# A change to a kernel

A Trainium2 kernel in raw Bass. Each change is traced through the code before it is run; then its result is given, and at the end why.

## The inputs

From the reference program:

~~~python
D_MODEL = 1024
BATCH = 1
SEQ = 1024
DEPTH = 1
DEC_BATCH = 8
DEC_SEQ = 8
PAST_LEN = 1024
PAGE_SIZE = 128
D_MIX = D_MODEL
HEAD_DIM = 64
H_GLA = (3 * D_MIX) // (8 * HEAD_DIM)
GLA_DK = HEAD_DIM // 2
GLA_DV = HEAD_DIM
GLA_LR = 16
GLA_GATE_NORM = 16.0
GLA_CHUNK = 64
GLA_W = H_GLA * GLA_DV
POOL_WIDTH = D_MIX // 4
POOL_WINDOWS = (2, 4, 8, 16)
POOL_GROUP = POOL_WIDTH // 4
POOL_HIST = 16 - 1
H_FOX = (3 * D_MIX) // (8 * HEAD_DIM)
FOX_W = H_FOX * HEAD_DIM
Q_BLOCK = 128
N_META = 16
EPS = 1e-6
SPLIT_SIZES = (H_GLA * GLA_DK, H_GLA * GLA_DK, GLA_W, GLA_LR, GLA_W,
               POOL_WIDTH, POOL_WIDTH,
               FOX_W, FOX_W, FOX_W, H_FOX, FOX_W)
D_IN = sum(SPLIT_SIZES)
SPLIT_IDX = tuple(sum(SPLIT_SIZES[:i + 1]) for i in range(len(SPLIT_SIZES) - 1))
kernel_name = "hymba_gla_pool_fox_step"
_drawn_inputs = setup_inputs
def setup_inputs(seed: int = 0) -> dict:
    key = jax.random.key(seed)
    ks = jax.random.split(key, 24)
    n_pages = PAST_LEN // PAGE_SIZE
    n_used = DEC_BATCH * n_pages
    n_phys = (n_used * 5) // 4
    nrm = jax.random.normal
    page_table = jax.random.permutation(ks[0], n_phys)[:n_used].reshape(DEC_BATCH, n_pages).astype(jnp.int32)
    fox_bias_base = jnp.linspace(1.0, 4.0, H_FOX)[None, :]
    return {
        "x_prompt": nrm(ks[1], (BATCH, SEQ, D_MODEL), jnp.float32),
        "x_sample": nrm(ks[2], (DEC_BATCH, DEC_SEQ, D_MODEL), jnp.float32),
        "cache_fox_k": nrm(ks[3], (DEPTH, n_phys, PAGE_SIZE, H_FOX, HEAD_DIM), jnp.float32),
        "cache_fox_v": nrm(ks[4], (DEPTH, n_phys, PAGE_SIZE, H_FOX, HEAD_DIM), jnp.float32),
        "cache_fox_logf": jax.nn.log_sigmoid(2.0 + 0.5 * nrm(ks[5], (DEPTH, n_phys, PAGE_SIZE, H_FOX), jnp.float32)),
        "state_gla": 0.5 * nrm(ks[6], (DEPTH, DEC_BATCH, H_GLA, GLA_DK, GLA_DV), jnp.float32),
        "state_pool": nrm(ks[7], (DEPTH, DEC_BATCH, POOL_HIST, POOL_WIDTH), jnp.float32),
        "page_table": page_table,
        "meta_tokens": nrm(ks[8], (N_META, D_MODEL), jnp.float32),
        "norm_pre": 1.0 + 0.05 * nrm(ks[9], (DEPTH, D_MODEL), jnp.float32),
        "norm_post": 1.0 + 0.05 * nrm(ks[10], (DEPTH, D_MODEL), jnp.float32),
        "w_in": nrm(ks[11], (DEPTH, D_MODEL, D_IN), jnp.float32) * D_MODEL ** -0.5,
        "gla_w_up": nrm(ks[12], (DEPTH, GLA_LR, H_GLA * GLA_DK), jnp.float32) * GLA_LR ** -0.5,
        "gla_b_gate": 0.1 * nrm(ks[13], (DEPTH, H_GLA * GLA_DK), jnp.float32),
        "gla_norm": 1.0 + 0.05 * nrm(ks[14], (DEPTH, GLA_DV), jnp.float32),
        "pool_w": nrm(ks[15], (DEPTH, 4, POOL_GROUP, POOL_GROUP), jnp.float32) * POOL_GROUP ** -0.5,
        "pool_scale": 1.0 + 0.1 * nrm(ks[16], (DEPTH, POOL_WIDTH), jnp.float32),
        "fox_b_f": fox_bias_base + 0.3 * nrm(ks[17], (DEPTH, H_FOX), jnp.float32),
        "w_out": nrm(ks[18], (DEPTH, D_MIX, D_MODEL), jnp.float32) * D_MIX ** -0.5,
    }
def setup_inputs(seed=0):
    import zlib
    import numpy as np
    out = dict(_drawn_inputs(seed))
    spreads = {}
    factors = {'cache_fox_logf': 3.956}
    for name, (base, spread) in spreads.items():
        noise = np.random.default_rng([zlib.crc32(name.encode()), seed]).standard_normal(out[name].shape)
        drawn = base * np.exp(spread * noise) if base else spread * noise
        out[name] = __import__('jax').numpy.asarray(drawn.astype(out[name].dtype))
    for name, factor in factors.items():
        out[name] = (out[name] * factor).astype(out[name].dtype)
    return out
~~~

## The kernel

This version passes the check below. Parts that the changes do not touch are left out, as marked.

~~~python
from contextlib import ExitStack
import concourse.bass as bass
from concourse import mybir
F32 = mybir.dt.float32
F32R = mybir.dt.float32r
BF16 = mybir.dt.bfloat16
I32 = mybir.dt.int32
ALU = mybir.AluOpType
ACT = mybir.ActivationFunctionType
AX = mybir.AxisListType
P = 128
D = 1024
KT = D // P
SEQ, NMETA = 1024, 16
NB, TS = 8, 8
LP = NMETA + SEQ
NS = NB * TS
NT = LP + NS
TH = NT // 3
NTILE = SEQ // P
# ... lines 21 to 23 left out
PAGE, NPAGE = 128, 8
PAST = PAGE * NPAGE
HIST = 15
CH = 64
# ... lines 28 to 46 left out
C_FK, C_FV, C_GG, C_PG, C_FG = 9, 14, 17, 20, 22
# ... lines 48 to 50 left out
GBLOCKS = [(NMETA + P * j, P) for j in range(NTILE)] + [(LP, NS), (0, NMETA)]
PIECES = [(NMETA, SLOT), (NMETA + SLOT, SLOT), (NMETA + 2 * SLOT, NT - NMETA - 2 * SLOT)]
def side_jobs():
# ... lines 54 to 61 left out
    for j in range(NTILE):
        if j:
            gla += [("out", j - 1)]
        gla += [("scores", j), ("state", 2 * j + 1), ("state", 2 * j + 2)]
# ... lines 66 to 72 left out
STEPS = {1: (1, 10), 4: (2, 24), 5: (17, 24), 6: (14, 24), 8: (12, 24), 13: (8, 20), 14: (12, 24), 16: (6, 24)}
# ... lines 74 to 80 left out
P1_UNITS = [(j, c) for j in range(NTILE) for c in range(len(p1_chunks(j)))]
P2_UNITS = [(half, b) for half in range(2) for b in range(5 if half == 0 else 9)]
SAMPLE_THIRDS = [(0, 344), (344, 688), (688, 1024)]
def p2_shape(half, b):
    lo = NMETA + HALF * half
# ... lines 86 to 104 stand in the diff
        c0, c1 = p1_chunks(j)[c]
        return (c1 - c0) / 600 + 0.1
    for j, c in P1_UNITS:
        steps.append(([("S", ("P1", 0, j, c))], p1_cost(j, c), 0.0))
# ... lines 109 to 151 stand in the diff
        behind_samples += given == len(samples)
        if behind_samples > WO_BEHIND and k < KT:
            order.append(("W", k))
            if k:
                order.append(("X", k - 1))
            k += 1
        elif k == KT and n == len(steps) - 5:
            order.append(("X", KT - 1))
            order.append(("Y", ("proj", PROJ[0])))
        elif n == len(steps) - 2:
            order.append(("Y", ("proj", PROJ[1])))
    assert given == len(samples) and k == KT
    order.append(("V", behind))
    for n, t in enumerate(PROJ):
        if n >= 2:
            order.append(("Y", ("proj", t)))
        if n:
            order.append(("E", ("proj", PROJ[n - 1])))
        order.append(("S", ("proj", t)))
        if n == 0:
            order.append(("R", ("sum", 2, 1)))
    return order + [("E", ("proj", PROJ[-1]))]
# ... lines 174 to 176 left out
RING = [k for c in range(NCHUNK) for k in SIDE[c]] + [k for t, k in PLAN if t == "R"]
RI = {k: i for i, k in enumerate(RING)}
NSIDE = sum(len(SIDE[c]) for c in range(NCHUNK))
SUSERS = [k for t, k in PLAN if t == "S"]
SF = {k: i for i, k in enumerate(SUSERS)}
def slot_of(user):
    return SF[user] % 2
P1S = [k for k in SUSERS if k[0] == "P1"]
P2S = [k[1:] for k in SUSERS if k[0] == "P2"]
P2I = {k: i for i, k in enumerate(P2S)}
FULL2 = [k for k in P2S if k[2] > 0]
def adds_upto(p, half, b):
    return sum(k[2] > 0 for k in P2S[:P2I[p, half, b] + 1])
def build(nc, a, o):
    with ExitStack() as ctx:
        def sb(name, shape, dt=F32):
            return ctx.enter_context(nc.sbuf_tensor(name, shape, dt))
        def sem(name):
            return ctx.enter_context(nc.semaphore(name))
        YF = sb("YF", [P, 14 * NT])
# ... lines 197 to 199 left out
        VR = sb("VR", [P, 10, 384])
        ident = sb("ident", [P, P])
        identb = sb("identb", [P, P], BF16)
        causal = sb("causal", [P, CH])
        causal_s = sb("causal_s", [NS, NS])
        same_seq = sb("same_seq", [NS, NB])
        page_before = sb("page_before", [NS, NS])
        mask_T = sb("mask_T", [P, P], BF16)
        sel = sb("sel", [P, P], BF16)
        ones_k = sb("ones_k", [P, HD])
        nf_col = sb("nf_col", [P, 9, H])
        pmax = sb("pmax", [P, NTILE, 2, 3])
# ... lines 212 to 217 stand in the diff
        pool_w = sb("pool_w", [P, 2, P])
        small = sb("small", [P, 44])
        gpre = small[:, 0:8]
        bgate = small[:, 8:10]
# ... lines 222 to 224 left out
        one = small[:, 14:15]
# ... lines 226 to 232 left out
        ebend = sb("ebend", [P, 2, 25])
        gstate = sb("gstate", [P, 3, 2, DV])
        logf_t = sb("logf_t", [P, 9, H])
        f_sum = sb("f_sum", [H, NS])
        f_last = sb("f_last", [H, NB])
        q_odd = sb("q_odd", [P, H * P])
        ptab = sb("ptab", [1, NB * NPAGE], I32)
        pidx = sb("pidx", [NB * NPAGE, 1], I32)
        PS = ctx.enter_context(nc.psum_tensor("PS", [P, 8, 512], F32))
# ... lines 242 to 248 left out
        _, kpage, pagesB, kT, sprob, q_diag, sprobT0, junk, n3, PT, acc, m3, rec = stage(
# ... lines 250 to 254 left out
        wol_a, _, yh0, yl0, yh1, yl1, xres, zout, woh, wol_b, gpost = stage(
# ... lines 256 to 260 left out
        _, wuh, wul, _, low_h, low_l = stage(
            ("pad_c", [P, 2 * NT], F32), ("wuh", [P, GW], F32R), ("wul", [P, GW], F32R),
            ("pad_d", [P, 2 * NT - 2 * GW], F32), ("low_h", [P, NT], F32R), ("low_l", [P, NT], F32R))
        wo_raw_a, _, wo_raw_b = stage(("wo_raw_a", [P, 6, D], F32), ("pad_b", [P, 6 * NT + 8 * D], F32),
# ... lines 265 to 306 left out
        d_hist, d_idx, d_lf, d_ptab = sem("d_hist"), sem("d_idx"), sem("d_lf"), sem("d_ptab")
        d_nf, d_fl, d_s0 = sem("d_nf"), sem("d_fl"), sem("d_s0")
        d_out = sem("d_out")
        d_pool_out, d_state_out, d_k_out = sem("d_pool_out"), sem("d_state_out"), sem("d_k_out")
        d_k, d_v = [sem(f"d_k{g}") for g in range(NPAGE)], [sem("d_v0"), sem("d_v1")]
        d_nfs, d_nfp, d_nfq = sem("d_nfs"), sem("d_nfp"), sem("d_nfq")
        d_bias = [sem("d_bias0"), sem("d_bias1")]
        d_wo = [sem(f"d_wo{k}") for k in range(KT)]
        d_post, d_xres, d_y = sem("d_post"), sem("d_xres"), sem("d_y")
        consts_set, pool_step = sem("consts_set"), sem("pool_step")
        wz = sem("wz")
        sq_done, rms_done, xs_done = sem("sq_done"), sem("rms_done"), sem("xs_done")
        xt_full, xhi_done, xlo_done = sem("xt_full"), sem("xhi_done"), sem("xlo_done")
        wg_done, whi_done, wlo_done = sem("wg_done"), sem("whi_done"), sem("wlo_done")
        low_high = sem("low_high")
        wup_zero, d_wup, wup_sel, wup_high, wup_low = (
            sem("wup_zero"), sem("d_wup"), sem("wup_sel"), sem("wup_high"), sem("wup_low"))
        in_full = sem("in_full")
# ... lines 325 to 359 left out
        def ring_take(pe, key):
            n, free, before = place(key)
            if before:
                pe.wait_ge(free, before)
# ... lines 364 to 371 left out
        def drained(eng, key):
            _, free, before = place(key)
            eng.wait_ge(free, before + 1)
# ... lines 375 to 385 left out
        def s_head(user, i):
            return PS[:, 2 * slot_of(user) + i, :]
        def s_taken(pe, user):
            if SF[user] < 2:
                return
            last = SUSERS[SF[user] - 2]
            if last[0] == "P1":
                pe.wait_ge(p1_done, P1S.index(last) + 1)
            elif last[0] == "P2":
                pe.wait_ge(exp_done, 2 * P2I[last[1:]] + 2)
            else:
                s_emptied(pe, last)
# ... lines 398 to 401 left out
        def head_rows(h):
            return slice(DK * (h % 4), DK * (h % 4) + DK)
        def group_rows(h):
            return slice(0, P) if h < 4 else slice(0, 64)
# ... lines 406 to 416 left out
        def acc_add(eng, unit, i, done):
            p, half, b = unit
            q0, n, w = p2_shape(half, b)
            lo = NMETA + HALF * half
            at = q0 - lo
            eng.wait_ge(exp_done, 2 * P2I[unit] + i + 1)
            eng.wait_ge(pv_done, P2I[p, half, 0] + 1)
            before = adds_upto(*unit) - 1
            if before:
                eng.wait_ge(done, before)
            mine = acc[0:w, half, i, at:at + n]
            eng.tensor_tensor(mine, mine, pt_buffer(unit)[0:w, i, 0:n], ALU.add).then_inc(done, 1)
# ... lines 429 to 432 left out
        def x_halves(i):
            t = XORDER[i]
            for half in range(2):
                ks = slice(4 * half, 4 * half + 4)
                src = PS[:, (6, 1)[i % 2] + half, :].rearrange("p (k t) -> p k t", t=P)
                yield 2 * i + half + 1, [(src[:, :, r0:r1], (slice(0, P), ks, slice(col, col + r1 - r0)))
# ... lines 439 to 452 left out
        for c in range(NCHUNK):
            W_COUNT.append((W_COUNT[c - 2] if c >= 2 else 0) + 16 * len(CHUNKS[c]))
        @block.sync
        def _(sp):
# ... lines 457 to 553 left out
            def store_rows(which, src, t, done):
                dp, ds = (o["fox_" + which + x].rearrange("z b t h d -> (z b t) (h d)") for x in "ps")
                if t < NTILE:
                    sp.dma_start(dp[P * t:P * t + P], src[:, t, :]).then_inc(done, 16)
                else:
                    sp.dma_start(dp[P * t:LP], src[0:NMETA, t, :]).then_inc(done, 16)
                    sp.dma_start(ds, src[NMETA:NMETA + NS, t, :]).then_inc(done, 16)
# ... lines 561 to 571 left out
            for b in range(NB):
                u = b % 2
                for g in range(NPAGE):
                    if b:
                        sp.wait_ge(ring_full, RI[("page_kT", b - 1, g // 4, 2)] + 1)
# ... lines 577 to 581 left out
                if b >= 2:
                    sp.wait_ge(ring_full, RI[("s_probsT", b - 2, 1)] + 1)
# ... lines 584 to 588 left out
            drained(sp, ("s_attend", NB - 1))
# ... lines 590 to 593 left out
            drained(sp, ("rows", 2))
            sp.dma_start(gpost[:, :], a["norm_post"][0:1, :].to_broadcast([P, D])).then_inc(d_post, 16)
            for n, t in enumerate(PROJ):
                m = P if t < NTILE else NS
                rows = slice(P * t, P * t + P)
                x, y = ((a["x_prompt"][0, rows], o["y_p"][0, rows]) if t < NTILE else
# ... lines 600 to 603 left out
                for half in range(2):
                    cols = slice(D // 2 * half, D // 2 * half + D // 2)
# ... lines 606 to 613 left out
        def _(pool):
            g = pool
            n = [0]
            def link(ins):
                n[0] += 1
                ins.then_inc(pool_step, 1)
                g.wait_ge(pool_step, n[0])
            link(g.memset(wr[:, 0, :, LR + H:32], 0.0))
            g.memset(eps[:, :], EPS).then_inc(wz, 1)
            g.memset(w_up, 0.0).then_inc(wup_zero, 1)
            def keep(ap, pattern, base, mult, fill=0.0, op=ALU.is_ge, last=False):
                ins = g.affine_select(out=ap, in_=ap, compare_op=op, fill=fill, base=base, pattern=pattern,
                                      channel_multiplier=mult)
                if last:
# ... lines 628 to 633 stand in the diff
            for m in (ident, identb):
                link(g.memset(m[:, :], 0.0))
                keep(m[:, :], [[-1, P]], 0, 1, 1.0, ALU.not_equal, last=m is identb)
            g.wait_ge(d_idx, 16)
            g.indirect_dma_start(QK[0:NS, 3, 0:PAGE * H], None,
# ... lines 639 to 641 left out
            for i in range(4):
                r = slice(64 * (i % 2), 64 * (i % 2) + 64)
# ... lines 644 to 650 left out
            g.memset(ones_row, 1.0).then_inc(consts_set, 1)
# ... lines 652 to 660 left out
            keep(causal[0:CH, :], [[1, CH]], 0, -1, last=True)
# ... lines 662 to 669 left out
            for r in (slice(0, 64), slice(64, P)):
                link(g.memset(block_mean[r, r], 1.0 / DV))
            g.memset(pmax[:, :, :, :], -3e38).then_inc(pmax_low, 1)
            link(g.memset(ones_k[:, :], 1.0))
            link(g.memset(sel[:, :], 0.0))
            link(g.memset(sel[0:3, :], 1.0))
            link(g.memset(sel[64:67, :], 1.0))
            link(g.memset(mask_T[:, :], 0.0))
# ... lines 678 to 683 stand in the diff
            pq = pick_q[:, :].rearrange("p (h i q) -> p h i q", i=4, q=TS)[:, :, 0:2, :]
            keep(pq, [[0, 3], [0, 2], [1, TS]], 0, -1, 1.0, ALU.not_equal, last=True)
            for c in range(3, NCHUNK):
                w_low(g, c)
            g.wait_ge(in_full, NCHUNK)
# ... lines 689 to 691 left out
            def load_values(b, i):
                u = b % 2
                if b >= 2 and i == 0:
                    drained(g, ("s_attend", b - 2))
# ... lines 696 to 710 left out
            for kind, key in PLAN:
                if kind == "L":
                    load_values(*key)
                elif kind == "N" and key < 2:
                    g.wait_ge(p1_done, (key + 1) * len(P1_UNITS))
# ... lines 716 to 724 left out
        def _(act):
            n = [0]
            def link(ins):
                n[0] += 1
                ins.then_inc(act_step, 1)
                act.wait_ge(act_step, n[0])
# ... lines 731 to 751 left out
            def lf_high(t):
                cols = slice(TH * t, TH * t + TH)
# ... lines 754 to 789 left out
            def drain(key):
                kind = key[0]
                if kind == "gate":
                    _, g, t = key
# ... lines 794 to 819 left out
                elif kind == "pool":
                    _, i, q = key
# ... lines 822 to 848 left out
                elif kind == "meansq":
                    _, i, q = key
# ... lines 851 to 861 left out
            def store(c):
                src = chunk_psum(c)
                done = in_free[c % 2]
# ... lines 865 to 867 left out
                elif C_PV <= c < C_PV + 2:
# ... lines 869 to 873 left out
                    act.activation(thirds(pv), src, ACT.Copy).then_inc(done, 1)
# ... lines 875 to 877 left out
                elif C_FK <= c < C_FK + 3:
                    act.wait_ge(in_full, c + 1)
                    act.activation(thirds(QK[:, c - C_FK, :]), src, ACT.Copy).then_inc(done, 1)
                elif c in C_FQ:
# ... lines 882 to 884 left out
                    act.activation(thirds(QK[:, 3 + C_FQ.index(c), :]), src, ACT.Copy, scale=HD ** -0.5).then_inc(done, 1)
# ... lines 886 to 891 left out
                elif C_FV <= c < C_FV + 3:
# ... lines 893 to 896 left out
                    act.activation(thirds(Y[:, 5 + c - C_FV, :]), src, ACT.Copy).then_inc(done, 1)
# ... lines 898 to 940 left out
            def softmax_exp(user):
                if user[0] == "P2":
                    unit = user[1:]
                    p, half, b = unit
                    _, n_, w = p2_shape(half, b)
                    s_ready(act, user)
                    if b == 0:
                        if p:
                            act.wait_ge(ring_full, RI[("sum", p - 1, half)] + 1)
# ... lines 950 to 967 left out
            def wo_high(k):
                if k == 0:
                    drained(act, ("s_attend", NB - 1))
                act.wait_ge(d_wo[k], 16)
                act.activation(woh[:, k, :], wo_raw[k], ACT.Copy).then_inc(wohi_done, 1)
            def y_high(n_):
# ... lines 974 to 977 left out
                else:
                    drained(act, ("s_outT", NB - 1))
# ... lines 980 to 982 left out
            for kind, key in PLAN:
# ... lines 984 to 993 left out
                elif key[0] == "page_kT":
                    _, b, i, p = key
# ... lines 996 to 1002 left out
                elif key[0] == "s_probsT":
                    _, b, part = key
# ... lines 1005 to 1015 left out
        def _(dve):
            n = [0]
            def link(ins):
                n[0] += 1
                ins.then_inc(dve_step, 1)
                dve.wait_ge(dve_step, n[0])
# ... lines 1022 to 1076 left out
            dve.wait_ge(consts_set, 1)
# ... lines 1078 to 1082 left out
            def split_heads(j):
                c0, m = GBLOCKS[j]
                if j >= 2:
                    dve.wait_ge(ring_full, RI[("out", j - 2)] + 1)
                for g, r, n_ in ((0, P, 4), (1, 64, 2)):
                    ins = dve.tensor_tensor(q_heads[j % 2][0:r, 4 * g:4 * g + n_, 0:m],
                                            E[0:r, g, c0:c0 + m][:, None, :].to_broadcast([r, n_, m]),
                                            head_of[0:r, 0:n_, None].to_broadcast([r, n_, m]), ALU.mult)
                ins.then_inc(qheads_done, 1)
            def drain(key):
# ... lines 1093 to 1120 left out
                elif kind == "scores":
                    j = key[1]
                    src = ring_ready(dve, key)
                    for i in range(2):
                        r = slice(CH * i, CH * i + CH)
# ... lines 1126 to 1140 left out
                elif kind == "sample_q":
# ... lines 1142 to 1145 left out
                    for j in range(2):
                        cols = slice(32 * j, 32 * j + 32)
# ... lines 1148 to 1154 left out
                elif kind == "sample_state":
# ... lines 1156 to 1161 left out
                    part = gstate_s[:, j]
                    dve.tensor_tensor(part, part, src[:, 0:H * DV].rearrange("p (h v) -> p h v", h=H),
                                      ALU.add).then_inc(freed(key), 1)
            def store(c):
                src = chunk_psum(c)
                done = in_free[c % 2]
                if c == C_LF:
                    lf_rest(2)
                elif C_GV <= c < C_GV + 3:
                    dve.wait_ge(in_full, c + 1)
                    dve.tensor_copy(thirds(Y[:, c - C_GV, :]), src).then_inc(done, 1)
                elif c == C_GKA:
# ... lines 1174 to 1176 left out
                    dve.tensor_tensor(thirds(E[:, 4, :]), thirds(E[:, 4, :]), src, ALU.mult).then_inc(done, 1)
                elif c == C_GQA:
                    dve.wait_ge(in_full, c + 1)
                    dve.scalar_tensor_tensor(out=thirds(E[:, 0, :]), in0=src, scalar=DK ** -0.5,
                                             in1=thirds(E[:, 0, :]), op0=ALU.mult, op1=ALU.mult).then_inc(done, 1)
                elif c == C_QKB:
# ... lines 1183 to 1187 left out
                    dve.scalar_tensor_tensor(out=thirds(E[0:64, 1, :]), in0=src[0:64], scalar=DK ** -0.5,
                                             in1=thirds(E[0:64, 1, :]), op0=ALU.mult, op1=ALU.mult).then_inc(done, 1)
# ... lines 1190 to 1199 left out
                elif c in GATES:
                    g = gtmp[GATES.index(c) % 2]
                    dve.wait_ge(gexp_done, GATES.index(c) + 1)
                    if c < C_FG:
# ... lines 1204 to 1207 left out
                        for t in range(3):
                            c0, c1 = max(TH * t, NMETA), TH * t + TH
                            yt = Y[:, c - C_GG, c0:c1]
                            ins = dve.tensor_tensor(yt, yt, src[:, t, c0 - TH * t:], ALU.mult)
# ... lines 1212 to 1216 left out
                    ins.then_inc(done, 1)
# ... lines 1218 to 1221 left out
            def pool_windows(i):
# ... lines 1223 to 1229 left out
                for v, pa, pb_, lead, n_ in ((pv, psA, psB, 1, LP), (hx[i], hA, hB, 2, HX)):
                    cut = (lambda x, r, s0, s1, ld=lead: x[r, s0:s1] if ld == 1 else x[r, :, s0:s1])
                    views.append((v, pa, pb_, n_, cut))
# ... lines 1233 to 1238 left out
                every, low, high = slice(0, P), slice(0, 64), slice(64, P)
                add("a", "v", every, 1)
                if i == 0:
                    add("b", "a", high, 2)
                    ends = ((low, "a", 2), (high, "b", 4))
                else:
# ... lines 1245 to 1247 left out
                    ends = ((low, "a", 8), (high, "b", 16))
                for r, which, w in ends:
# ... lines 1250 to 1257 left out
            def extra(c):
# ... lines 1259 to 1262 left out
                if c == 2:
# ... lines 1264 to 1267 left out
                    dve.wait_ge(consts_set, 2)
# ... lines 1269 to 1279 left out
                if c == 3:
                    dve.wait_ge(e_done, 2)
                    for g, r in ((0, P), (1, 64)):
                        for s, e_, c0, c1, w in ((0, NMETA, 0, 1, NMETA), (NMETA, LP, 1, 17, CH), (LP, NT, 17, 25, TS)):
                            b = E[0:r, 4 + g, s:e_].rearrange("p (c t) -> p c t", t=w)
                            ins = dve.tensor_tensor(b, ebend[0:r, g, c0:c1, None].to_broadcast([r, c1 - c0, w]), b,
# ... lines 1286 to 1291 left out
                if c == 4:
                    dve.wait_ge(consts_set, 3)
                    dve.tensor_scalar(ftmp[:, 0:LP], fcum[:, 0:LP], -1.0, None, ALU.mult).then_inc(negF_done, 1)
                if c == C_PV:
                    dve.wait_ge(consts_set, 4)
                if c in (C_PV, C_PV + 1):
                    pool_windows(c - C_PV)
                if c == C_PV + 1:
                    dve.wait_ge(d_fl, 16)
                    fs = f_sum[:, :].rearrange("h (b t) -> h b t", t=TS)
                    dve.tensor_tensor(fs, f_last[:, :, None].to_broadcast([H, NB, TS]), fs, ALU.subtract
                                      ).then_inc(fnew_done, 1)
                if c == 13:
                    dve.wait_ge(orstd_done, 3)
                    for i in range(3):
                        y = Y[:, i, NMETA:NT]
                        dve.scalar_tensor_tensor(out=y, in0=y, scalar=gnorm[:, 0:1], in1=E[:, 3 + i, NMETA:NT],
                                                 op0=ALU.mult, op1=ALU.mult).then_inc(o_normed, 1)
                    dve.wait_ge(o_normed, 3)
            for c in range(1, NCHUNK + 1):
# ... lines 1312 to 1317 left out
            def sample_queries():
                dve.wait_ge(qdiag_zero, 1)
                chunk_stored(dve, C_FQ[2])
                for p_ in range(3):
                    for i in range(2):
                        r = slice(64 * i, 64 * i + 64)
# ... lines 1324 to 1326 left out
            def row_max(user):
                _, p, j, c = user
                c0, c1 = p1_chunks(j)[c]
# ... lines 1330 to 1336 left out
                for i in range(2):
                    ins = dve.tensor_tensor_reduce(junk[:, n_ % 2, i, 0:c1 - c0], s_head(user, i)[:, 0:c1 - c0], nf_row[i][:, c0:c1],
                                                   1.0, -3e38, ALU.add, ALU.max, pmax[:, j, i, c:c + 1])
                ins.then_inc(p1_done, 1)
            def split_max(p):
                dve.wait_ge(n3_zero, 1)
                dve.wait_ge(p1_done, (p + 1) * len(P1_UNITS))
                if p:
                    drained(dve, ("rows", p - 1))
# ... lines 1346 to 1355 left out
            def finish(user):
# ... lines 1357 to 1364 left out
                for n_half, cols in enumerate((slice(0, D // 2), slice(D // 2, D))):
# ... lines 1366 to 1376 left out
            for kind, key in PLAN:
                if kind == "E":
                    finish(key)
                elif kind == "S" and key[0] == "P1":
                    row_max(key)
                elif kind == "N":
# ... lines 1383 to 1394 left out
                if kind != "R":
                    continue
                if key[0] == "sum":
                    _, p, half = key
# ... lines 1399 to 1404 left out
                elif key == ("page_kT", 0, 0, 0):
                    sample_queries()
                elif key[0] == "s_scores":
                    _, b, i = key
                    u = b % 2
                    c0, c1 = SAMPLE_THIRDS[i]
                    if i == 2:
                        c1 += TS
# ... lines 1413 to 1415 left out
                    dve.tensor_tensor_reduce(sprob[:, u, c0:c1], src[0:96, 0:c1 - c0], sprob[:, u, c0:c1], 1.0, -3e38,
                                             ALU.add, ALU.max, smax[:, u, i:i + 1]).then_inc(freed(key), 1)
                    if i == 2:
                        for k in range(3):
                            drained(dve, ("s_scores", b, k))
                        dve.tensor_reduce(nmax[0:96, u:u + 1], smax[:, u, :], AX.X, ALU.max, negate=True
                                          ).then_inc(smax_done, 1)
                elif key[0] == "s_attend":
# ... lines 1424 to 1430 left out
                elif key[0] == "s_outT":
                    src = ring_ready(dve, key)
                    c0 = LP + TS * key[1]
                    for i in range(2):
                        r = slice(64 * i, 64 * i + 64)
                        y = Y[r, 5:8, c0:c0 + TS]
# ... lines 1437 to 1440 left out
        def _(pe):
            pe.wait_ge(consts_set, 1)
# ... lines 1443 to 1462 left out
            def low_rank(t):
                cols = slice(TH * t, TH * t + TH)
                for k in range(KT):
                    both = (PS[0:64, 0, 0:TH], wh[:, 0, k, 0:64], xh[:, k, cols])
                    rest = (PS[0:32, 0, 0:TH], wh[:, 0, k, 0:32], xl[:, k, cols])
                    if k:
                        pe.matmul(*rest, start=False, stop=False)
                    ins = pe.matmul(*both, start=(k == 0), stop=(k == KT - 1))
                    if k == 0:
                        pe.matmul(*rest, start=False, stop=False)
                ins.then_inc(in_full if t == 2 else lf_full, 1)
            def first_chunks():
                rows_at = {(0, 3): 6, (0, 7): 7}
                for t in range(3):
# ... lines 1477 to 1488 left out
                    cols = slice(TH * t, TH * t + TH)
# ... lines 1490 to 1498 left out
            def project_in(c):
# ... lines 1500 to 1503 left out
                first, last = STEPS.get(c - 1, (3, 3 * KT))
                given = 0
                for t in range(3):
                    cols = slice(TH * t, TH * t + TH)
                    m = chunk_width(c)
                    out = PS[0:m, 3 * (c % 2) + t, 0:TH]
                    for k in range(KT):
# ... lines 1511 to 1517 left out
                        upto = len(jobs) * (min(max(step, first), last) - first) // (last - first)
                        for key in jobs[given:upto]:
                            side(key)
                        given = upto
            def side(key):
                kind = key[0]
                out = ring_take(pe, key)
                if kind == "gate":
                    _, g, t = key
# ... lines 1527 to 1530 left out
                    cols = slice(TH * t, TH * t + TH)
# ... lines 1532 to 1538 left out
                elif kind == "page_prefix":
                    pe.wait_ge(page_scanned, H)
                    pe.wait_ge(consts_set, 3)
# ... lines 1542 to 1547 left out
                elif kind == "v_rows":
                    b = key[1]
                    col, m = GBLOCKS[b]
                    if b == 0:
                        pe.wait_ge(consts_set, 4)
# ... lines 1553 to 1566 left out
                elif kind == "pool":
                    _, i, q = key
# ... lines 1569 to 1583 left out
                elif kind == "state":
# ... lines 1585 to 1591 left out
                    rows = slice(r0, r0 + m)
                    kd = kd_meta if c == 0 else kd_rows[rows, b, :]
                    for h in range(H):
                        ins = pe.matmul(out[head_rows(h), DV * (h // 4):DV * (h // 4) + DV],
                                        kd[:, DK * h:DK * h + DK], VR[rows, b, DV * h:DV * h + DV],
                                        start=True, stop=True)
                elif kind == "scores":
                    j = key[1]
                    pe.wait_ge(qheads_done, j + 1)
                    for h in range(H):
                        r = group_rows(h)
                        for i in range(2):
                            c0 = NMETA + P * j + CH * i
                            ins = pe.matmul(out[CH * i:CH * i + CH, CH * h:CH * h + CH], E[r, 2 + h // 4, c0:c0 + CH],
                                            q_heads[j % 2][r, h, CH * i:CH * i + CH], start=True, stop=True)
                elif kind == "out":
                    j = key[1]
                    drained(pe, ("scores", j))
# ... lines 1610 to 1655 left out
                elif kind == "meansq":
                    _, i, q = key
# ... lines 1658 to 1660 left out
                elif kind in ("k_rows", "fv_rows"):
                    t = key[1]
                    src = QK if kind == "k_rows" else Y[:, 5:8, :]
                    last = C_FK if kind == "k_rows" else C_FV
                    if t == 0:
                        chunk_stored(pe, last + 1)
                        chunk_stored(pe, last + 2)
# ... lines 1668 to 1676 left out
            def page_kT(key):
                _, b, i, p = key
# ... lines 1679 to 1684 left out
            def sample_scores(key):
                _, b, i = key
                c0, c1 = SAMPLE_THIRDS[i]
                for n_ in range(c0 // 512, (c1 - 1) // 512 + 1):
                    for p_ in range(3):
                        drained(pe, ("page_kT", b, n_, p_))
                out = ring_take(pe, key)
                pe.wait_ge(qdiag_done, 1)
                for p_ in range(3):
                    ins = pe.matmul(out[32 * p_:32 * p_ + 32, 0:c1 - c0], q_diag[:, p_, b, :],
                                    kT[:, b % 2, p_, c0:c1], start=True, stop=True)
                if i == 2:
                    at = slice(c1 - c0, c1 - c0 + TS)
# ... lines 1698 to 1702 left out
            def sample_probsT(key):
                _, b, part = key
# ... lines 1705 to 1707 left out
                for g in range(4):
                    c0 = PAGE * (4 * part + g)
                    ins = pe.transpose(out[:, 96 * g:96 * g + 96], sprob[:, u, c0:c0 + PAGE], ident[0:96, 0:96])
                if part:
                    ins = pe.transpose(out[0:TS, 384:480], sprob[:, u, PAST:PAST + TS], ident[0:96, 0:96])
                ins.then_inc(ring_full, 1)
            def sample_attend(key):
                b = key[1]
                u = b % 2
                drained(pe, ("s_probsT", b, 0))
                drained(pe, ("s_probsT", b, 1))
                out = ring_take(pe, key)
                pe.wait_ge(d_v[u], 16 * (NPAGE + 1) * (b // 2 + 1))
                for g in range(NPAGE + 1):
                    for p_ in range(3):
                        cols, qs = slice(P * p_, P * p_ + P), slice(32 * p_, 32 * p_ + 32)
                        v = v_pages[u][:, g, cols] if g < NPAGE else v_new[:, u, cols]
                        pt = sprobT[u][:, g, qs] if g < NPAGE else sprobT[u][0:TS, g, qs]
                        ins = pe.matmul(out[32 * p_:32 * p_ + 32, 0:P], pt, v, start=(g == 0), stop=(g == NPAGE))
                ins.then_inc(ring_full, 1)
            def sample_outT(key):
                drained(pe, ("s_attend", key[1]))
                out = ring_take(pe, key)
                pe.transpose(out[:, 0:96], s_rows, ident[0:96, 0:96]).then_inc(ring_full, 1)
            chunk_stored(pe, NCHUNK - 2)
            def top_scores(user):
                _, p, j, c = user
                c0, c1 = p1_chunks(j)[c]
                q0 = NMETA + P * j
                d0 = max(c0, q0)
                s_taken(pe, user)
                if SF[user] == 1:
                    chunk_stored(pe, NCHUNK - 1)
                for i in range(2):
                    rows = slice(64 * i, 64 * i + 64)
# ... lines 1743 to 1751 stand in the diff
                q0, n_, w = p2_shape(half, b)
                d1 = min(P * b + P, q0 + n_) - q0
                s_taken(pe, user)
                drained(pe, ("rows", p))
                for i in range(2):
                    rows = slice(64 * i, 64 * i + 64)
                    pe.matmul(s_head(user, i)[0:w, 0:n_], QK[rows, p, P * b:P * b + w], QK[rows, 3 + p, q0:q0 + n_],
                              start=True, stop=False)
                for i in range(2):
                    rows = slice(64 * i, 64 * i + 64)
# ... lines 1762 to 1770 stand in the diff
                q0, n_, w = p2_shape(half, b)
                at = q0 - NMETA - HALF * half
                last = 4 if half == 0 else 8
                if b == 0 and (p or half):
                    pe.wait_ge(o_free, 2 * p + half)
                for i in range(2):
                    pe.wait_ge(exp_done, 2 * P2I[unit] + i + 1)
                    h = 2 * p + i
                    ins = pe.matmul(PS[64 * i:64 * i + 64, 4, at:at + n_], VR[0:w, b, HD * h:HD * h + HD],
                                    pt_buffer(unit)[0:w, i, 0:n_], start=(b == 0), stop=(b == last))
                ins.then_inc(pv_done, 1)
            def prob_sums(key):
                _, p, half = key
# ... lines 1784 to 1790 left out
            def max_rows(key):
                out = ring_take(pe, key).bitcast(BF16)
                pe.wait_ge(n3_done, key[1] + 1)
                for j in range(NTILE):
                    ins = pe.transpose(out[:, P * j:P * j + P], n3[:, j, :], identb[:, :])
                ins.then_inc(ring_full, 1)
            def project_out(user):
# ... lines 1798 to 1805 left out
                for half in range(2):
                    cols = slice(512 * half, 512 * half + 512)
# ... lines 1808 to 1812 left out
            for kind, key in PLAN:
                if kind == "V":
                    attend(key)
                elif kind == "S" and key[0] == "P1":
                    top_scores(key)
                elif kind == "S" and key[0] == "P2":
                    key_scores(key)
                elif kind == "S":
                    project_out(key)
                elif kind != "R":
                    continue
                elif key[0] == "page_kT":
                    page_kT(key)
                elif key[0] == "s_scores":
                    sample_scores(key)
                elif key[0] == "s_probsT":
                    sample_probsT(key)
                elif key[0] == "s_attend":
                    sample_attend(key)
                elif key[0] == "s_outT":
                    sample_outT(key)
                elif key[0] == "sum":
                    prob_sums(key)
                elif key[0] == "rows":
# ... lines 1837 to 1844 left out
def kernel(**inputs):
# ... lines 1846 to 1858 left out
    return tuple(r.results[0][f"out_{name}_dram"] for name, _ in OUTPUTS)
~~~

## The check

Each version is built for the chip and then run in the instruction-level simulator with its race detector on. The run must end, and the outputs must be finite and agree with the reference within bounds. A version can fail by a data race, a semaphore race, a deadlock, NaN or inf, wrong values, a read of memory that it has not written, or a refusal by the build. The simulator fills memory that was never written with NaN and refuses most reads of bytes that still belong to an earlier tile.

## Change 1, to the kernel above

~~~diff
--- before.py
+++ after.py
@@ -86,19 +86,23 @@
     hi = lo + HALF
     q0 = max(lo, P * b)
     return q0, hi - q0, min(P, hi - P * b)
-def sample_steps():
-    steps = []
+def sample_bunches():
+    bunches = []
     for b in range(NB):
-        keys = [("R", ("page_kT", b, i, p), 0.4) for i in range(2) for p in range(3)]
-        scores = [("R", ("s_scores", b, i), 0.65) for i in range(3)]
-        before = [("R", ("s_probsT", b - 1, 0), 0.5), ("R", ("s_probsT", b - 1, 1), 0.6),
-                  ("R", ("s_attend", b - 1), 2.0), ("R", ("s_outT", b - 1), 0.2)] if b else []
+        keys = [("R", ("page_kT", b, i, p), 0.45) for i in range(2) for p in range(3)]
+        scores = [("R", ("s_scores", b, i), 0.6) for i in range(3)]
+        turns = [("R", ("s_probsT", b - 1, 0), 0.45), ("R", ("s_probsT", b - 1, 1), 0.55)] if b else []
+        attend = [("R", ("s_attend", b - 1), 2.0)] if b else []
         loads = [("L", (b + 1, i), 0.0) for i in range(3)] if 1 <= b < NB - 1 else []
-        steps += keys[:2] + before[:1] + keys[2:4] + before[1:2] + keys[4:] + before[2:3]
-        steps += loads[:1] + scores[:1] + loads[1:2] + scores[1:2] + loads[2:] + scores[2:] + before[3:]
+        back = [("R", ("s_outT", b - 2), 0.2)] if b > 1 else []
+        bunches.append(back + keys[:2] + turns[:1])
+        bunches.append(keys[2:4] + turns[1:])
+        bunches.append(keys[4:])
+        bunches.append(attend + loads[:1] + scores[:1])
+        bunches.append(loads[1:] + scores[1:])
     last = NB - 1
-    return steps + [("R", ("s_probsT", last, 0), 0.5), ("R", ("s_probsT", last, 1), 0.6),
-                    ("R", ("s_attend", last), 2.0), ("R", ("s_outT", last), 0.2)]
+    bunches.append([("R", ("s_outT", last - 1), 0.2), ("R", ("s_probsT", last, 0), 0.5), ("R", ("s_probsT", last, 1), 0.6)])
+    return bunches + [[("R", ("s_attend", last), 2.0)], [("R", ("s_outT", last), 0.2)]]
 def plan():
     steps = []
     def p1_cost(j, c):
@@ -109,43 +113,50 @@
     steps.append(([("N", 0)], 0.0, 3.0))
     steps.append(([("R", ("rows", 0))], 0.0, 1.5))
     soon, later = [], []
-    behind = None
+    behind, rest = None, []
     for p in range(3):
         ahead = list(P1_UNITS) if p < 2 else []
         for n, (half, b) in enumerate(P2_UNITS):
             now, soon, later = soon, later, []
+            sums = [item for item in now if item[0] == "R" and item[1][0] == "sum"]
+            now = rest + [item for item in now if item not in sums]
+            rest = []
             cost = p2_shape(half, b)[1] / 240 + 0.2
             now.append(("S", ("P2", p, half, b)))
+            upto = len(P1_UNITS) - round(len(P1_UNITS) * max(0, 1 - (n + 1) / 10))
+            while ahead and len(P1_UNITS) - len(ahead) < upto:
+                j, c = ahead.pop(0)
+                if now[-1][1][0] == "P2":
+                    now.append(("S", ("P1", p + 1, j, c)))
+                else:
+                    rest.append(("S", ("P1", p + 1, j, c)))
+                cost += p1_cost(j, c)
+                if not ahead:
+                    soon.append(("N", p + 1))
+                    later.append(("R", ("rows", p + 1)))
             if behind:
                 now.append(("V", behind))
                 if behind[2] == (4 if behind[1] == 0 else 8):
                     later.append(("R", ("sum", behind[0], behind[1])))
+            now += sums
             behind = (p, half, b)
-            upto = len(P1_UNITS) - round(len(P1_UNITS) * max(0, 1 - (n + 1) / 10))
-            while ahead and len(P1_UNITS) - len(ahead) < upto:
-                j, c = ahead.pop(0)
-                now.append(("S", ("P1", p + 1, j, c)))
-                cost += p1_cost(j, c)
-                if not ahead:
-                    soon.append(("N", p + 1))
-                    later.append(("R", ("rows", p + 1)))
             steps.append((now, cost, 0.0))
     assert not soon and not later
-    samples = sample_steps()
+    samples = sample_bunches()
     ends = len(P1_UNITS) + 2 + 2 * len(P2_UNITS) - SAMPLES_EARLY
     whole = sum(c for _, c, _ in steps[:ends])
-    given, spent, all_samples = 0, 0.0, sum(c for _, _, c in samples)
+    given, spent, all_samples = 0, 0.0, sum(c for some in samples for _, _, c in some)
     order, done, k, behind_samples = [], 0.0, 0, 0
     for n, (items, cost, least) in enumerate(steps):
         order += items
         done += cost
         here = 0.0
         while n >= 2 and given < len(samples) and (
-                here < least or n + 1 >= ends or spent + samples[given][2] / 2 < all_samples * done / whole):
-            kind, key, c = samples[given]
-            order.append((kind, key))
-            spent += c
-            here += c
+                here < least or n + 1 >= ends or spent + sum(c for _, _, c in samples[given]) / 2 < all_samples * done / whole):
+            for kind, key, c in samples[given]:
+                order.append((kind, key))
+                spent += c
+                here += c
             given += 1
             if n + 1 >= ends and len(samples) - given < 4:
                 break
@@ -212,6 +223,8 @@
         nm, nm_r = sb("nm", [P, NTILE, 2]), sb("nm_r", [P, NTILE, 2])
         smax = sb("smax", [96, 2, 3])
         mask_neg = sb("mask_neg", [P, P], BF16)
+        ident_h, mask_neg_h = sb("ident_h", [P, 2, P], BF16), sb("mask_neg_h", [P, 2, P], BF16)
+        mask_T_h = sb("mask_T_h", [P, 2, P], BF16)
         pick_q = sb("pick_q", [TS, 96], BF16)
         mask_new = sb("mask_new", [TS, TS], BF16)
         block_mean = sb("block_mean", [P, P])
@@ -628,6 +641,11 @@
                     ins.then_inc(consts_set, 1)
                 else:
                     link(ins)
+            def in_halves(out, full):
+                for part in range(2):
+                    mine, other = slice(64 * part, 64 * part + 64), slice(64 - 64 * part, 128 - 64 * part)
+                    link(g.tensor_copy(out[mine, part, :], full[mine, :]))
+                    link(g.tensor_copy(out[other, part, :], full[mine, :]))
             g.dma_start(pidx[:, :], a["page_table"].rearrange("b (g a) -> (b g) a", a=1)).then_inc(d_idx, 16)
             g.dma_start(ptab[:, :], a["page_table"].rearrange("(a b) g -> a (b g)", a=1)).then_inc(d_ptab, 16)
             link(g.memset(one[:, :], 1.0))
@@ -678,6 +696,9 @@
             keep(mask_T[:, :], [[1, P]], 0, -1, NEG)
             link(g.memset(mask_neg[:, :], 0.0))
             keep(mask_neg[:, :], [[-1, P]], 0, 1, NEG)
+            in_halves(ident_h, identb)
+            in_halves(mask_neg_h, mask_neg)
+            in_halves(mask_T_h, mask_T)
             link(g.memset(mask_new[:, :], 0.0))
             keep(mask_new[:, :], [[-1, TS]], 0, 1, NEG)
             link(g.memset(pick_q[:, :], 0.0))
@@ -1743,9 +1764,11 @@
                     ins = pe.matmul(s_head(user, i)[:, 0:c1 - c0], QK[rows, 3 + p, q0:q0 + P], QK[rows, p, c0:c1],
                                     start=True, stop=(d0 >= c1))
                 if d0 < c1:
-                    for i in range(2):
-                        ins = pe.matmul(s_head(user, i)[:, d0 - c0:c1 - c0], identb[:, :], mask_neg[:, d0 - q0:c1 - q0],
-                                        start=False, stop=True)
+                    for part in range(2):
+                        for i in range(2):
+                            rows = slice(64 * i, 64 * i + 64)
+                            ins = pe.matmul(s_head(user, i)[:, d0 - c0:c1 - c0], ident_h[rows, part, :],
+                                            mask_neg_h[rows, part, d0 - q0:c1 - q0], start=False, stop=(part == 1))
                 ins.then_inc(s_full, 1)
             def key_scores(user):
                 _, p, half, b = user
@@ -1762,9 +1785,11 @@
                     ins = pe.matmul(s_head(user, i)[0:w, 0:n_], sel[rows, 0:w], m3[rows, p % 2, q0 - NMETA:q0 - NMETA + n_],
                                     start=False, stop=(d1 <= 0))
                 if d1 > 0:
-                    for i in range(2):
-                        ins = pe.matmul(s_head(user, i)[0:w, 0:d1], identb[:, 0:w], mask_T[:, q0 - P * b:q0 - P * b + d1],
-                                        start=False, stop=True)
+                    for part in range(2):
+                        for i in range(2):
+                            rows = slice(64 * i, 64 * i + 64)
+                            ins = pe.matmul(s_head(user, i)[0:w, 0:d1], ident_h[rows, part, 0:w],
+                                            mask_T_h[rows, part, q0 - P * b:q0 - P * b + d1], start=False, stop=(part == 1))
                 ins.then_inc(s_full, 1)
             def attend(unit):
                 p, half, b = unit
~~~

### Trace

1. Hunks in order.
 - `sample_steps` becomes `sample_bunches`: sample items go in groups, and `s_outT` moves one sequence later.
 - `plan()` moves `sum` items behind `V`. It puts one P1 unit between P2 and `V`, and the others go into `rest` for the next step. The sample loop now hands out whole bunches.
 - New SBUF: `ident_h`, `mask_neg_h`, `mask_T_h`, each [P, 2, P] BF16, 512 B per partition, 1536 B in all.
 - Pool gains `in_halves`, called three times with 4 copies each, all through `link` on `pool_step`.
 - `top_scores` and `key_scores` replace each 128-row mask matmul by two 64-row ones, into banks `2 * slot_of(user) + i`.

2. Does `in_halves` put the right rows in place? For part 0, `mine` is 0:64 and `other` is 64:128, so both halves of `out[:, 0, :]` receive full[0:64]. For part 1, `mine` is 64:128 and `other` is 0:64, so both receive full[64:128]. All 256 (partition, part) rows are written. The four copies write disjoint blocks, and nothing is left as NaN.

3. Is the product still identity times mask? For head 1, rows are 64:128. Part 0 sums ident[k, m] * mask[k, n] over k in 0..63, and part 1 over 64..127. The total is the old 128-row sum. Each product has one nonzero identity factor per output row, so in fp32 the masked value is the same. With `w` = 16 (taking HALF as 512, half 0, b = 4: q0 = 512, n_ = 16), `ident_h[rows, 1, 0:16]` is all zero and part 1 adds zero, as rows 64..127 did before. Column ranges keep their old expressions.

4. Do the flags and banks hold? The opening QK matmul has `start=True` over columns that contain the masked ones. Both mask parts have `start=False`, so they add where the bits are set. `stop` comes at part 1. The Trainium skill (PSUM) warns that two row tiles writing one bank × quadrant together collide. Head 0 always uses rows 0:64 and bank 2s, and head 1 uses rows 64:128 and bank 2s+1. The QK and `sel[rows, ...]` matmuls follow the same pairing, so every bank has one row tile throughout the group. `ins` is the last matmul (part 1, i = 1), and matmuls complete in program order, so `s_full` covers all of them.

5. Are the sources finished when Pool copies them? `mask_neg` and `mask_T` end in `keep(...)` without `last`, so `link` waits on each. `identb` ends with `last=True`, which increments `consts_set` with no Pool wait. Many Pool instructions follow it, each waited on (`ones_k`, `sel`, `mask_T`, `mask_neg`). By the Trainium skill's GPSIMD page, each core takes instructions in order and completion needs all eight, so a waited later instruction implies that `identb` has landed. The cross-core read hazard, 0:64 to 64:128, is closed by those waits. The skill does not say whether a Pool copy may start its output on a different partition from its input; both starts are quadrant starts, 0 and 64. A small doubt remains.

6. Who makes PE wait for the new buffers? They are written after `mask_neg` and before `keep(pq, ..., last=True)`. Between `mask_neg` and that keep there are only `link` steps on Pool's own semaphore, so a PE wait that covered `mask_neg` had to be on that `consts_set` increment or on something later on Pool. `pe.wait_ge(consts_set, 4)` is in `v_rows`. Whatever covered `mask_neg` covers the copies too.

7. P1 placement by hand. In a step with two P1 units, `now[-1]` is the P2 item, so the first P1 is appended. Then `now[-1][1][0]` is "P1" and the second goes to `rest`. The next step starts with `rest`. At n = 9 `upto` is all units, and a unit may sit in `rest` while N(p+1) is in `soon`. Step 10 builds `rest + [N]`, so the last P1 comes before N. `rows` follows at step 11. `rest` is empty by step 11, so no unit is lost at the end of p.

8. Can P1 before V deadlock? `acc_add` waits `pv_done` for (p, half, 0), which may come later in the plan than S P2(b=1). PE then issues one P1 first, whose `s_taken` waits on the user two back: either a `rest` P1, served by DVE before that P2 item, or P2(b=0), served by ACT. Neither waits for the pending V. PE then reaches V, which needs only exp and `o_free`. No ring take stands between P2 and V, because sums went behind V and rows and N stay ahead of P2.

9. Are sums still in time? Sum(p, 0) is queued at n = 5 and now stands at the end of step 7. Sum(p, 1) stands at the end of step 2 of p+1. ACT waits for sum(p-1, half) at b == 0: half 0 at step 0 of p, after step 7 of p-1; half 1 at step 5, after step 2. Both precede. Could `o_free` depend on the sum? V(p, 1, 0) is in step 6 and waits `o_free` 2p+1, while sum(p, 0) was already at step 7 before the change, so the increment comes from something else. Its lines are left out.

10. Bunches. b = 0 has keys, then scores. b = 1 has probsT(0,0), probsT(0,1), attend(0). b = 2 opens with outT(0), and so on to outT(5) at b = 7; the tail gives outT(6), probsT(7), attend(7), outT(7). Each key appears once. `s_rows` is one buffer: attend(b) sits in the fourth bunch of b+1, outT(b) in the first of b+2, and attend(b+1) in the fourth of b+2, so every transpose precedes the next overwrite. DVE's guarding lines in the `s_attend` branch are left out; the order makes such a wait meetable.

11. Pool's `load_values(b+1, 0)` waits for attend(b-1), which stands directly before it in the same bunch. SP waits for probsT(b-2, 1), in the second bunch of b-1. Page loads wait for page_kT(b-1, ...). All point backwards.

12. Do the import asserts hold? There are 40 + 1 + 2 = 43 bunches. At n+1 = `ends` only outT(7) is left, before the change and after it, and it is given in that step, so the last is given at the same step as before. `k` advances from there as before. The last three are the probsT bunch, attend(7) and outT(7), each well formed. `RING`, `SUSERS` and `P2S` are rebuilt from the plan, and slots and counts follow.

13. Weighing. No fault was found. The riskiest new access is PE's read of `ident_h[64:128, 0, :]`, written across partitions by Pool; `link` and the later `keep(pq, ..., last=True)` close it. The remaining risks are the unseen space total with 1536 B more, the partition shift on Pool, and left-out waits around the reordered sums. The forecast is a pass.

Verdict before the run: it passes the check (chance of passing: 80 in 100).

### Result

The version failed with a data race.

~~~text
RaceCondition: Serialization hazard (Pool instruction with Q7 core 4 reading SBUF partitions 64-79 then Pool instruction with Q7 core 0 reading SBUF partitions 64-79): the earlier instruction completes at semaphore $116 >= 16 and engine Pool has only waited for $116 >= 0 when the current instruction issues; two Q7 cores both reading, or both writing, the same 16 SBUF partitions at the same time can corrupt data and hang the Pool engine (seen on trn2 hardware). Make the Pool engine wait for the earlier instruction's completion before it issues the current one.
Earlier instruction:
I-1356 :  PL DMACopy out=[dt.float32@YF_set+12144:[[15456, 64], [1, 768]]] in=[dt.float32@in_cache_fox_logf_dram_set:[[768, 80], [1, 768]], dt.int32@pidx_set:[[1, 64], [1, 1]], R[Pool_last_index_1354]] queue=qPoolDynamic mode=Copy oob_is_err=True cce_op=AluOpType.bypass single_packet=False ant_dge_precooked=False  update:S[d_lf]+=16
Current instruction:
I-1436 :  PL TensorCopy wait:S[pool_step]>=37 out=[dt.bfloat16@ident_h_set+16512:[[256, 64], [1, 128]]] in=[dt.bfloat16@identb_set+8192:[[128, 64], [1, 128]]]  update:S[pool_step]++1
~~~

## Trying a fix

The message pairs two Pool instructions. The earlier one, I-1356, is the page-table gather into `QK[0:NS, 3, ...]`, whose completion adds 16 to `d_lf`; it is charged with core 4 reading partitions 64-79. The current one, I-1436, reads `identb` at 8192 / 128 = partition 64 and writes `ident_h` at 16512 = 64 * 256 + 128: the part 1 `out[mine, part, :]` copy. Its cores count from the operand's start, so core 0 reads 64-79. `pool_step >= 37` orders compute, not the gather's completion; Pool waited for `d_lf` only to 0. `in_halves` brought in these reads starting at 64. Pool must wait for `d_lf` before the first such read. One wait before the first call covers all three calls, the mask copies included.

~~~diff
--- before.py
+++ after.py
@@ -697,4 +697,5 @@
             link(g.memset(mask_neg[:, :], 0.0))
             keep(mask_neg[:, :], [[-1, P]], 0, 1, NEG)
+            g.wait_ge(d_lf, 16)
             in_halves(ident_h, identb)
             in_halves(mask_neg_h, mask_neg)
~~~

The gather was issued earlier on Pool after `d_idx`, and its own completion supplies the 16, so the wait can be met and no reverse dependency appears. Every `in_halves` copy is then after the gather, and `link` separates the copies. Remaining risks are another increment of `d_lf` or another unfinished Pool DMA in left-out lines, and a fault in the reordered plan that this early race hid. A pass is more likely than not. Chance of passing: 77 in 100.

The patched version passed the check.

The pass confirms that waiting for `d_lf` removes the reported race and that nothing behind it failed; the patched version was not run on a chip. The patch cures the fault that the message reports and keeps all of the change. It orders more than the named pair: Pool starts none of the copies, nor anything behind them, until the gather lands. The part 0 copies read from partition 0, so the wait could also stand just before the first part 1 copy; that placement was not run.

## Why change 1 failed

The rule is the message's: two Q7 cores may not both read, or both write, the same 16 partitions at the same time, and Pool must wait for the earlier instruction's completion. Before the change, the printed Pool lines starting at 64 were memsets, which read nothing; printed `keep` calls started at 0. The hazard is real on trn2; whether this pair overlaps there is unclear and not run: by the GPSIMD page, the waited `link` steps suggest core 4's share was over.

The trace in hindsight. Step 5 went wrong where it says that the cross-core read hazard "is closed by those waits". The waits do cover the read of `identb` after its write, but the step looked only for such stale data. It never asked which core reads `full[mine, :]` when `mine` is `slice(64, 128)`, nor which earlier Pool instruction was still open.

The printed code showed the start at 64 and `g.indirect_dma_start` standing before the copies, with no printed Pool wait on `d_lf` up to them. It did not show that the DMA's core 4 reads partitions 64-79, since `QK[0:NS, ...]` and `pidx` lie on partitions 0 to 63; only the message says so.

The doubt it kept, whether a copy may start its output on another partition than its input, missed too: I-1436 reads and writes partitions 64 to 127. Step 13 named `ident_h[64:128, 0, :]` as riskiest, whereas the refused copy is part 1, reading `identb`. Step 8's list of users two back leaves out the case of a P1 unit appended right behind the P2 item of the step before; that unit too stands ahead of the later P2 item in the plan and is served by DVE, so the step's answer is not changed. The counts of 1536 B and 43 bunches, and the sum placements of step 9, recount correctly, and the patched version keeps that plan and those copies.

To carry over. When a change adds a Pool compute instruction, map its Q7 cores from each operand's start partition. Check that Pool has waited for every earlier Pool instruction in which a different core may read the 16 partitions that a core now reads, or write those that it now writes. An operand that starts at a partition other than 0, in either instruction, is the sign to look for. Count indirect DMAs with their own semaphore among them, even where their printed operands lie on other partitions, as here.
